# A change to a kernel

A Trainium2 kernel in Tile. Each change is traced through the code before it is run; then its result is given, and at the end why.

## The inputs

From the reference program:

~~~python
D_MODEL = 2048
BATCH = 1
SEQ = 512
DEPTH = 1
CHUNK = 64
PLE_DIM = 256
EPS = 1e-6
A_HEADS = 8
A_HEAD_DIM = 128
A_WIDTH = A_HEADS * A_HEAD_DIM
IDX_HEADS = 16
IDX_DIM = 64
TOPK_MAX = 256
R_HEADS = 8
R_KEY_DIM = 128
R_VAL_DIM = 128
R_WIDTH = R_HEADS * R_VAL_DIM
ROPE_BASE = 10000.0
N_BUCKETS = 32
MAX_DISTANCE = 128
SPLITS = (A_WIDTH, A_WIDTH, A_WIDTH, A_WIDTH,
          IDX_HEADS * IDX_DIM, IDX_DIM, IDX_HEADS,
          R_HEADS * R_KEY_DIM, R_HEADS * R_KEY_DIM,
          R_WIDTH, R_WIDTH,
          D_MODEL, D_MODEL)
IN_WIDTH = int(sum(SPLITS))
SPLIT_POINTS = tuple(int(s) for s in np.cumsum(SPLITS)[:-1])
kernel_name = 'hybrid_dsa_retention_gated_block'
_drawn_inputs = setup_inputs
def setup_inputs(seed: int = 0) -> dict:
    key = jax.random.key(seed)
    ks = jax.random.split(key, 14)
    f32 = jnp.float32
    x = jax.random.normal(ks[0], (BATCH, SEQ, D_MODEL), f32)
    p = jax.random.normal(ks[1], (DEPTH, BATCH, SEQ, PLE_DIM), f32)
    offsets = jax.random.randint(ks[2], (BATCH, 1), 0, 64) * CHUNK
    positions = (offsets + jnp.arange(SEQ)[None, :]).astype(jnp.int32)
    w_in = jax.random.normal(ks[3], (DEPTH, D_MODEL, IN_WIDTH), f32) * D_MODEL ** -0.5
    norm_gain = 1.0 + 0.02 * jax.random.normal(ks[4], (DEPTH, D_MODEL), f32)
    w_a_out = jax.random.normal(ks[5], (DEPTH, A_WIDTH, D_MODEL), f32) * A_WIDTH ** -0.5
    w_b_out = jax.random.normal(ks[6], (DEPTH, R_WIDTH, D_MODEL), f32) * R_WIDTH ** -0.5
    w_o = jax.random.normal(ks[7], (DEPTH, D_MODEL, D_MODEL), f32) * D_MODEL ** -0.5
    ret_gn_gain = 1.0 + 0.02 * jax.random.normal(ks[8], (DEPTH, R_WIDTH), f32)
    w_ple = jax.random.normal(ks[9], (DEPTH, PLE_DIM, D_MODEL), f32) * PLE_DIM ** -0.5
    w_ple_gate = jax.random.normal(ks[10], (DEPTH, D_MODEL, D_MODEL), f32) * D_MODEL ** -0.5
    rel_bias = 0.5 * jax.random.normal(ks[11], (N_BUCKETS, A_HEADS), f32)
    final_gain = 1.0 + 0.02 * jax.random.normal(ks[12], (D_MODEL,), f32)
    return {'x': x, 'p': p, 'positions': positions, 'w_in': w_in, 'norm_gain': norm_gain,
            'w_a_out': w_a_out, 'w_b_out': w_b_out, 'w_o': w_o, 'ret_gn_gain': ret_gn_gain,
            'w_ple': w_ple, 'w_ple_gate': w_ple_gate, 'rel_bias': rel_bias,
            'final_gain': final_gain}
def setup_inputs(seed=0):
    import zlib
    import numpy as np
    out = dict(_drawn_inputs(seed))
    spreads = {}
    factors = {'norm_gain': 4.383, 'ret_gn_gain': 8.0, 'rel_bias': 3.247, 'final_gain': 2.908}
    for name, (base, spread) in spreads.items():
        noise = np.random.default_rng([zlib.crc32(name.encode()), seed]).standard_normal(out[name].shape)
        drawn = base * np.exp(spread * noise) if base else spread * noise
        out[name] = __import__('jax').numpy.asarray(drawn.astype(out[name].dtype))
    for name, factor in factors.items():
        out[name] = (out[name] * factor).astype(out[name].dtype)
    return out
~~~

## The kernel

This version passes the check below. Parts that the changes do not touch are left out, as marked.

~~~python
import collections
import contextlib
import heapq
import math
import concourse.bass as bass
import concourse.tile as tile
from concourse import mybir
F32 = mybir.dt.float32
F32R = mybir.dt.float32r
BF = mybir.dt.bfloat16
I32 = mybir.dt.int32
AF = mybir.ActivationFunctionType
OP = mybir.AluOpType
L = 512
D = 2048
KT = D // 128
NH = 8
NT = L // 128
EPS = 1e-6
NEG = -1e30
TOFF = [0, 128, 384, 768]
JOFF = [0, 512, 1024]
IOFF = [0, 0, 256, 640]
TWO_PI_INV = 1.0 / (2.0 * math.pi)
ROUND = 12582912.0
PI_A, PI_B = 6.25, 0.03125
PI_C = 0.00193500518798828125
PI_D = 2.0 * math.pi - PI_A - PI_B - PI_C
PI_CLAMP = 3.1415925
def block_kernel(tc, xT, pT, posb, posq, w_in, w_v, w_ik, w_a, w_b, w_o, w_ple, w_gate,
# ... lines 31 to 33 left out
    with contextlib.ExitStack() as ctx:
        cp = ctx.enter_context(tc.tile_pool(name="consts", bufs=1))
        up = ctx.enter_context(tc.tile_pool(name="slots", bufs=U_BUFS))
        bp = ctx.enter_context(tc.tile_pool(name="big", bufs=BIG_BUFS))
        wp = ctx.enter_context(tc.tile_pool(name="weights", bufs=W_BUFS))
        sm = ctx.enter_context(tc.tile_pool(name="small", bufs=8))
        pp = ctx.enter_context(tc.tile_pool(name="psum", bufs=8, space=bass.MemoryType.PSUM))
        dp = ctx.enter_context(tc.tile_pool(name="dram", bufs=1, space=bass.MemoryType.DRAM))
        if MANUAL:
            ctx.enter_context(tc.manual_schedule())
        def U(name, dt=F32):
            return up.tile([128, L], dt, name=name, tag="u")
        def B(name, dt=F32):
            return bp.tile([128, 1280], dt, name=name, tag="b")
        def P(name):
            return pp.tile([128, L], F32, name=name, tag="p")
        def S(name, n):
            return sm.tile([128, n], F32, name=name, tag=f"s{n}")
        def tok(t):
            return slice(128 * t, 128 * t + 128)
# ... lines 54 to 57 left out
        unfinished = {}
        state = {"raw": 0, "split": 0, "rate": BG_RATE}
        pool_units = []
        in_raws = set()
        def raw(src, k0, nk, cols, plus=None):
            raws.append((src, k0, nk, cols, plus))
            return len(raws) - 1
        def block(src, chunks, cols=128):
            ids, k0 = [], 0
            for nk in chunks:
                ids.append(len(units))
                units.append((raw(src, k0, nk, cols), None, nk, cols))
                k0 += nk
            return ids
        def block_pair(s1, s2):
            b11, b12, b21, b22 = (s1, 0), (s2, 0), (s1, 8), (s2, 8)
            first = len(units)
            w11 = raw(*b11, 8, 128)
            t = raw(*b12, 8, 128, b22)
            w21, w22 = raw(*b21, 8, 128), raw(*b22, 8, 128)
            for r, plus in ((w11, b12), (t, b11), (w21, None), (w11, None), (t, w21), (t, None), (w22, None)):
                units.append((r, plus, 8, 128))
            return list(range(first, first + 7))
        def view(t, nk, cols):
            return t.rearrange("p a c -> p (a c)")[:, 0:nk * cols].rearrange("p (a c) -> p a c", c=cols)
        def add_block(r, b):
            src, k0 = b
            pool.dma_start(out=raw_tiles[r], in_=src[:, k0:k0 + 8, :], accum_op=OP.add)
        def load_to(n):
            need = max((u[0] for u in units[:n]), default=-1) + 1
            while state["raw"] < need:
# ... lines 89 to 92 left out
                else:
                    t = wp.tile([128, 8, 128], F32, name="wraw", tag="wraw", bufs=RAW_BUFS)
# ... lines 95 to 99 left out
        def split_to(n):
            while state["split"] < min(n, len(units)):
# ... lines 102 to 107 left out
                if i in in_raws:
                    t = wp.tile([128, 2, 512], F32R, name="whl", tag="wraw", bufs=RAW_BUFS)
# ... lines 110 to 112 left out
                else:
                    h, l = (view(wp.tile([128, 8, 128], F32R, name=n, tag=n), nk, cols) for n in ("wh", "wl"))
                act.activation(h, raw, AF.Copy)
                e = pool if nk * cols == 1024 and any(a <= i < b for a, b in pool_units) else dve
                def rest(r=r, plus=plus, e=e, l=l, raw=raw, h=h):
                    if unfinished.pop(r, None) is None:
                        return
                    e.tensor_sub(l, raw, h.bitcast(F32))
                    if isinstance(plus, int):
                        dve.tensor_add(raw, raw, view(raw_tiles[plus], nk, cols))
                    elif plus is not None:
                        add_block(r, plus)
                unfinished[r] = rest
                later(1 if e is dve else 2, rest)
                loaded[i] = (h, l)
                state["split"] += 1
        todo = collections.deque()
        bg = collections.deque()
        soon = []
        tick = [0, 0]
        def later(n, f):
            if n <= 0:
                return f()
            tick[1] += 1
            heapq.heappush(soon, (tick[0] + n, tick[1], f))
        def step():
            tick[0] += 1
            while soon and soon[0][0] <= tick[0]:
                heapq.heappop(soon)[2]()
            f = todo.popleft() if todo else None
            if f is not None:
                f()
            elif bg and tick[0] % state["rate"] == 0:
                bg.popleft()()
        def drain():
            while todo or soon:
                step()
        def ksteps(ids):
            return [(i, k) for i in ids for k in range(units[i][2])]
        def gemms(jobs, ahead=None, order=None, each=None):
# ... lines 153 to 155 left out
            for s in order:
                for ps, seq, (_, w, parts, c, _) in zip(pss, seqs, jobs):
                    i, k = seq[s]
                    if k == 0:
# ... lines 160 to 171 left out
        ALL = slice(0, L)
        def gemm(ids, parts, name, c=ALL, order=None):
            return gemms([(ids, slice(0, 128), parts, c, name)], order=order)[0]
        LO, HI = slice(0, 256), slice(256, 512)
        PRODUCTS = ("a11", "s3", "a12", "s1", "s2", "a22", "s4")
        def gemm_pair(ids, X, done):
            p, v, q, r = (P("ps_" + n) for n in ("p", "v", "q", "r"))
            E = {}
            def copy(n, src):
                E[n] = U(n)
                act.activation(E[n], src, AF.Copy)
            def out(f, x, y, i, c):
                t = U("e_t")
                f(t, x, y)
                done(t[:, LO], t[:, HI], i, c)
            def fourth():
                E["d"] = U("e_d")
                dve.tensor_sub(E["d"], r, E["pv"])
            def fifth():
                copy("e2", p)
                out(dve.tensor_sub, E["d"], E["e2"], 1, HI)
# ... lines 193 to 200 left out
            }
            for n, (i, o) in enumerate(zip(ids, (p, v, q, r, p, v, r))):
                split_to(i + AHEAD)
                load_to(i + AHEAD + LOADS)
# ... lines 205 to 212 left out
        def combos(lo, hi, name, keep=None):
            X = {n: [None] * 8 for n in PRODUCTS}
            T = {}
            def parts(n, k, src):
                t = U(name + n, F32R)
                act.activation(t[:, LO], src, AF.Copy)
                dve.tensor_sub(t[:, HI], src, t[:, LO].bitcast(F32))
                if keep is None:
                    X[n][k] = t
                else:
                    later(2, lambda: sp.dma_start(keep(n, k), t.bitcast(F32)))
            def sums(k):
                x, y = lo(k), hi(k)
                t1, t2 = T[k] = U("t1"), U("t2")
                dve.tensor_sub(t2[:, LO], x[:, LO], x[:, HI])
                dve.tensor_sub(t1[:, LO], x[:, HI], y[:, HI])
                dve.tensor_sub(t1[:, HI], t1[:, LO], x[:, LO])
                dve.tensor_add(t2[:, HI], y[:, LO], t1[:, HI])
            def one(k, i):
# ... lines 232 to 237 left out
                elif i == 2:
                    parts("s1", k, T[k][0][:, LO])
                    parts("s2", k, T[k][0][:, HI])
                else:
                    parts("s4", k, T.pop(k)[1][:, HI])
                    parts("a22", k, hi(k)[:, HI])
            return X, one
        X_STEPS = 4
        K8 = (8, 8)
        col = lambda g, m: w_in[g + m]
        AQ, AK, AZ, IQ, RQ, RK, RZ, GA, GB = 0, 8, 16, 24, 32, 40, 48, 56, 72
        u_ik = block(w_ik, (2, 2, 4, 4, 4), 208)
        u_iq = [None] + [block(col(IQ, m), K8) for m in range(1, 8)]
        u_r, u_rv = [], []
        for h in range(NH):
            if h % 4 == 0:
                u_rv.append(block(w_v[h // 4], (2,) * 8, 512))
            if h < NH - 1:
                u_r.append([block(col(g, h), K8) for g in (RQ, RK)])
            else:
                ids = [block(col(g, h)[:, k:k + 8, :], (8,)) for k in (0, 8) for g in (RQ, RK)]
                u_r.append([ids[0] + ids[2], ids[1] + ids[3]])
        u_rz = [block_pair(col(RZ, h), col(RZ, h + 1)) for h in range(0, NH, 2)]
        u_gb = [block_pair(col(GB, m), col(GB, m + 1)) for m in range(0, 16, 2)]
        u_ga = [block_pair(col(GA, m), col(GA, m + 1)) for m in range(0, 16, 2)]
        u_az = [block_pair(col(AZ, h), col(AZ, h + 1)) for h in range(0, AZ_PAIRED, 2)]
        u_wb = [block(w_b[m], (8,)) for m in range(16)]
        u_a, u_av = [], []
        for h in range(NH):
            if h % 4 == 0:
                u_av.append(block(w_v[2 + h // 4], (2,) * 8, 512))
            u_a.append([block(col(g, h), K8) for g in (AQ, AK)])
        u_az += [block(col(AZ, h), K8) for h in range(AZ_PAIRED, NH)]
        PAIRED = [m + 8 * i for m in range(8) for i in range(2)]
        u_wa = {m: block(w_a[m], (8,)) for m in PAIRED}
# ... lines 273 to 279 left out
        g_sb = cp.tile([128, 40], F32, name="g_sb")
# ... lines 281 to 294 left out
        cs = cp.tile([128, 130], F32, name="cs")
        ident, invf, halfpi = cs[:, 0:128], cs[:, 128:129], cs[:, 129:130]
        pos_i = U("pos_i", I32)
        posq_i = cp.tile([128, 128], I32, name="posq_i")
        tb = cp.tile([128, 65], F32, name="tb")
        ones = cp.tile([128, 128], F32, name="ones")
        dve.memset(ones, 1.0)
        mhalf = cp.tile([128, 16], F32, name="mhalf")
# ... lines 303 to 305 left out
        def rms_acc(src, k, c=ALL):
            sq = U("sq")
            act.activation(sq[:, c], src, AF.Square)
            i = k % 2
            if acc[i] is None:
                acc[i] = sq
            else:
                (pool, dve)[i].tensor_add(acc[i][:, c], acc[i][:, c], sq[:, c])
        warm = U("warm", BF)
        dve.memset(warm, 0.0)
        wact = cp.tile([128, 16], F32, name="wact")
# ... lines 317 to 320 left out
        def x_split(k):
            h = U("hh", F32R)
            l = U("hl", F32R)
            act.activation(h, xs[k], AF.Copy, scale=ng[:, k:k + 1])
            dve.scalar_tensor_tensor(l, xs[k], ng[:, k:k + 1], h.bitcast(F32), op0=OP.mult, op1=OP.subtract)
            hparts.append((h, l))
        def rstd_nat(name, ts=range(NT)):
            ps = P("ps_ms")
            for t in ts:
                pe.matmul(ps[:, t:t + 1], acc[0][:, tok(t)], ones[:, 0:1], start=True, stop=True)
            r = cp.tile([128, NT], F32, name=name)
            c = slice(ts[0], ts[-1] + 1)
            dve.tensor_scalar(r[:, c], ps[:, c], 1.0 / D, EPS, op0=OP.mult, op1=OP.add)
            pool.tensor_tensor(r[:, c], r[:, c], mhalf[:, c], op=OP.pow)
            return r
        def bcast(r, name, ts=range(NT)):
            ps = P("ps_bc")
            for t in ts:
                pe.matmul(ps[:, tok(t)], r[:, t:t + 1].to_broadcast([128, 128]), ident, start=True, stop=True)
            o = U(name)
            c = slice(128 * ts[0], 128 * ts[-1] + 128)
            act.activation(o[:, c], ps[:, c], AF.Copy)
            return o, ps
# ... lines 344 to 353 left out
        for k in range(2, KT):
# ... lines 355 to 357 left out
            if k == 11:
                todo.extend([None] * 5)
        for k in range(KT):
            todo.extend([lambda k=k: rms_acc(xs[k], k), None])
        ps_ikw, ps_iq0 = gemms([(u_ik, slice(0, 80), hparts, ALL, "ps_ikw"),
                                (u_ik, slice(80, 208), hparts, slice(128, L), "ps_iq")], 2)
        def iq_split(ps):
            ta = U("ta", F32R)
            tz = U("tz", F32R)
            act.activation(ta[0:64, 128:], ps[0:64, 128:], AF.Copy)
            act.activation(tz[64:128, 128:], ps[64:128, 128:], AF.Copy)
            dve.tensor_sub(ta[64:128, 128:], ps[0:64, 128:], ta[0:64, 128:].bitcast(F32))
            dve.tensor_sub(tz[0:64, 128:], ps[64:128, 128:], tz[64:128, 128:].bitcast(F32))
            return ta, tz
        R = {}
        kraw = U("kraw")
        act.activation(kraw[:80, :], ps_ikw[:80, :], AF.Copy)
        ix = iq_split(ps_iq0)
        def f_sum():
            dve.tensor_add(acc[0], acc[0], acc[1])
        def f_rnat():
            R["nat"] = rstd_nat("r_nat")
            acc[0] = acc[1] = None
            r2w = cp.tile([128, NT], F32, name="r2w")
            dve.tensor_mul(r2w, R["nat"], R["nat"])
            dve.tensor_scalar(r2w, r2w, 2.0 ** -5, None, op0=OP.mult)
            R["r2w"] = r2w
        wq = cp.tile([128, NT, 16], F32, name="wq")
        def f_keys1():
            ps = P("ps_kn")
            for t in range(NT):
# ... lines 389 to 397 left out
                dve.bn_stats(kst[:, 6 * t:6 * t + 6], kn[:, c])
                dve.bn_aggr(kmv[:, 2 * t:2 * t + 2], kst[:, 6 * t:6 * t + 6])
            krs = S("krs", 4)
            dve.tensor_scalar(krs, kmv.rearrange("p (t c) -> p t c", c=2)[:, :, 1], EPS, None, op0=OP.add)
            pool.tensor_tensor(krs, krs, mhalf[:, 0:NT], op=OP.pow)
            R["k"] = kn, kmv, krs
        def f_keys2():
            kn, kmv, krs = R["k"]
            kd = U("kd")
            for t in range(NT):
                c = slice(128 * t, 128 * t + 64)
                for s in range(2):
                    dve.tensor_scalar(kd[:, 128 * t + 64 * s:128 * t + 64 * s + 64], kn[:, c],
                                      kmv[:, 2 * t:2 * t + 1], krs[:, t:t + 1], op0=OP.subtract, op1=OP.mult)
            R["kd"] = kd
        def f_keys3():
            ps = P("ps_kT")
            for t in range(NT):
                pe.transpose(ps[:, tok(t)], R["kd"][:, tok(t)], ident)
            ikh = U("ikh", F32R)
            ikl = U("ikl", F32R)
            act.activation(ikh, ps, AF.Copy)
            dve.tensor_sub(ikl, ps, ikh.bitcast(F32))
            R["ik"] = ikh, ikl
        relf = U("relf")
        thr = cp.tile([128, 128], F32, name="thr")
        d3 = cp.tile([128, 3, 32], BF, name="d3")
        def f_bcast():
            R["b"] = bcast(R["nat"], "r_b")[0]
        def f_pos():
            rel_i = U("rel_i", I32)
            pool.tensor_tensor(rel_i, pos_i, pos_i[:, 0:1].to_broadcast([128, L]), op=OP.subtract)
            dve.tensor_copy(relf, rel_i)
            pool.tensor_tensor(posq_i, posq_i, pos_i[:, 0:1].to_broadcast([128, 128]), op=OP.subtract)
            dve.tensor_copy(thr, posq_i)
            dve.tensor_scalar(thr, thr, tb[:, 64:65], None, op0=OP.add)
            dl = cp.tile([128, 32], F32, name="dl")
            dve.tensor_sub(dl, tb[:, 0:32], tb[:, 32:64])
            for i in range(3):
                dve.tensor_copy(d3[:, i, :], dl)
                if i < 2:
                    dve.tensor_sub(dl, dl, d3[:, i, :])
        def f_rope1():
            ang = U("ang")
            dve.tensor_copy(ang, pos_i)
            dve.tensor_scalar(ang, ang, invf, None, op0=OP.mult)
            kk = U("kk")
            dve.tensor_scalar(kk, ang, TWO_PI_INV, ROUND, op0=OP.mult, op1=OP.add)
            dve.tensor_scalar(kk, kk, ROUND, None, op0=OP.subtract)
            R["ang"], R["kk"] = ang, kk
        def f_turns(i):
            ang = R["ang"]
            for c in (PI_A, PI_B, PI_C, PI_D)[2 * i:2 * i + 2]:
                dve.scalar_tensor_tensor(ang, R["kk"], -c, ang, op0=OP.mult, op1=OP.add)
            if i:
                dve.tensor_scalar(ang, ang, PI_CLAMP, -PI_CLAMP, op0=OP.min, op1=OP.max)
        def f_rope2():
            ang = R["ang"]
            st = U("st")
            act.activation(st, ang, AF.Sin)
            dve.scalar_tensor_tensor(ang, ang, -1.0, ang, op0=OP.mult, op1=OP.max)
            ct = U("ct")
            act.activation(ct, ang, AF.Sin, scale=-1.0, bias=halfpi)
            R["ct"], R["st"] = ct, st
        def f_rope3():
            ct, st, r_b = R["ct"], R["st"], R["b"]
            dve.tensor_mul(ct, ct, r_b)
            dve.tensor_mul(st[0:64, :], st[0:64, :], r_b[0:64, :])
            dve.scalar_tensor_tensor(st[64:128, :], st[64:128, :], -1.0, r_b[64:128, :], op0=OP.mult, op1=OP.mult)
        N3 = [None] * 3
        todo.extend(N3 * 2 + [f_sum] + N3 + [f_rnat] + N3 * 3 + [f_bcast, None, f_keys1] + N3 * 3 + [f_keys2] + N3 * 2 + [f_keys3] + N3 * 2)
        later(80, f_pos)
        later(96, f_rope1)
        later(104, lambda: f_turns(0))
        later(112, lambda: f_turns(1))
        later(120, f_rope2)
        later(128, f_rope3)
        def index_score(n, lhsT, t):
            ikh, ikl = R["ik"]
            ln = 128 * (t + 1)
            ps = P("ps_is")
            q = lhsT[:, tok(t)]
            pe.matmul(ps[:, :ln], q, ikh[:, :ln], start=True, stop=False)
            pe.matmul(ps[:, :ln], q, ikl[:, :ln], start=False, stop=True)
            rl = U("relu")
            act.activation(rl[:, :ln], ps[:, :ln], AF.Relu)
            if n == 0 and t == 1:
                R["isc"] = B("isc")
            a = R["isc"][:, IOFF[t]:IOFF[t] + ln]
            if n == 0:
                dve.tensor_scalar(a, rl[:, :ln], wq[:, t, n:n + 1], None, op0=OP.mult)
            else:
                dve.scalar_tensor_tensor(a, rl[:, :ln], wq[:, t, n:n + 1], a, op0=OP.mult, op1=OP.add)
        def index_tile(m, ix):
            todo.extend(N3)
            for s in range(2):
                for t in range(1, NT):
                    todo.append(lambda s=s, t=t: index_score(2 * m + s, ix[s], t))
        index_tile(0, ix)
        for m in range(1, 8):
            ix = iq_split(gemm(u_iq[m], hparts, "ps_iq", slice(128, L)))
            index_tile(m, ix)
        mneg = cp.tile([128, 1280], BF, name="mneg")
        def f_masks():
            for t in range(1, NT):
                o = IOFF[t] + 128 * t + 64
                dve.memset(R["isc"][0:64, o:o + 64], -3.2e38)
            dve.memset(mneg[:, 0:128], 0.0)
            dve.memset(mneg[0:64, 64:128], NEG)
        todo.append(f_masks)
        def topk_round(t, last):
            a = R["isc"][:, IOFF[t]:IOFF[t] + 128 * (t + 1)]
            m8 = S("m8", 8)
            dve.max(m8, a)
            dve.match_replace(out=a, in_to_replace=m8, in_values=a, imm_value=-3.39e38)
            if last:
                dve.tensor_scalar(mneg[:, TOFF[t]:TOFF[t] + 128 * (t + 1)], a, -3.3e38, NEG,
                                  op0=OP.is_gt, op1=OP.mult)
        scr = dp.tile([NH, 128, 1280], F32, name="scr")
        bias_e = {}
        def bias_mask(g, j):
            ln = 128 * (g // 8 + 1)
            if j == 0:
                mk = bp.tile([128, 2560], BF, name="mk", tag="b")
                bias_e[g] = [mk[:, L * i:L * i + L] for i in range(4)]
            q = 4 * g + j
            dve.tensor_scalar(bias_e[g][j][:, :ln], relf[:, :ln], thr[:, q:q + 1], None, op0=OP.is_ge)
        def bias_mm(g):
            t = g // 8
            ln = 128 * (t + 1)
            ps = P("ps_bias")
            for i in range(3):
                for j in range(4):
                    pe.matmul(ps[32 * j:32 * j + 32, :ln], d3[:, i, :], bias_e[g][j][:, :ln], start=(i == 0),
                              stop=(i == 2), tile_position=(0, 32 * j))
            e = U("bev")
            act.activation(e[:, :ln], ps[:, :ln], AF.Copy)
            r0 = 16 * (g % 8)
            dst = bass.AP(tensor=scr.tensor, offset=scr.offset + r0 * 1280 + TOFF[t],
                          ap=[[1280, 16], [128 * 1280, NH], [1, ln]])
            act.dma_start(dst, e[:, :ln])
        hd = dp.tile([56, 128, L], F32, name="hd")
        x_at = {(n, k): hd[8 * i + k] for i, n in enumerate(PRODUCTS) for k in range(8)}
        xn = {}
        def xn_load(k):
            for i in (k, k + 8):
                xn[i] = U("xn")
                sp.dma_start(xn[i], xT[:, i, :])
        def xn_norm(k):
            for i in (k, k + 8):
                dve.scalar_tensor_tensor(xn[i], xn[i], ng[:, i:i + 1], R["b"], op0=OP.mult, op1=OP.mult)
        _, h_step = combos(lambda k: xn[k], lambda k: xn[k + 8], "h", lambda n, k: x_at[n, k])
        bg.append(lambda: xn_load(0))
        for k in range(8):
            if k < 7:
                bg.append(lambda k=k: xn_load(k + 1))
            bg.append(lambda k=k: xn_norm(k))
            bg.extend([lambda k=k, i=i: h_step(k, i) for i in range(X_STEPS)])
        for r in range(16):
            for t in range(1, NT):
# ... lines 558 to 564 left out
        def split(src, name, lag=0):
            h = U(name + "h", F32R)
            l = U(name + "l", F32R)
            later(lag, lambda: act.activation(h, src, AF.Copy))
            later(lag and lag + 1, lambda: dve.tensor_sub(l, src, h.bitcast(F32)))
            return h, l
        def three(o, lhs, rhs, cl, cr):
            pe.matmul(o, lhs[0][:, cl], rhs[0][:, cr], start=True, stop=False)
            pe.matmul(o, lhs[0][:, cl], rhs[1][:, cr], start=False, stop=False)
            pe.matmul(o, lhs[1][:, cl], rhs[0][:, cr], start=False, stop=True)
        def values(ids, name):
            pss = [P("ps_vn") for _ in range(NT)]
            seq = ksteps(ids)
            for s, (i, k) in enumerate(seq):
                if k == 0:
                    split_to(i + AHEAD)
                    load_to(i + AHEAD + LOADS)
                h, l = loaded[i]
                a, b = hparts[s]
                for t in range(NT):
                    pe.matmul(pss[t], a[:, tok(t)], h[:, k], start=(s == 0), stop=False)
                    pe.matmul(pss[t], a[:, tok(t)], l[:, k], start=False, stop=False)
                    pe.matmul(pss[t], b[:, tok(t)], h[:, k], start=False, stop=(s == KT - 1))
                    step()
            vs = [U(name) for _ in range(NT)]
            for t in range(NT):
                act.activation(vs[t], pss[t], AF.Copy, scale=R["nat"][:, t:t + 1])
            return vs
        def flip(dst, src, n, pairs):
            d = dst[:, 0:128 * n].rearrange("p (t q) -> p t q", q=128)
            f = src[:, 0:128 * n].rearrange("p (t q) -> p t q", q=128)
            for i in pairs:
                a, b = divmod(i, 4)
                dve.transpose(out=d[32 * a:32 * a + 32, :, 32 * b:32 * b + 32],
                              in_=f[32 * b:32 * b + 32, :, 32 * a:32 * a + 32])
        yd, bd, zd = (dp.tile([NH, 128, L], F32, name=n) for n in ("yd", "bd", "zd"))
        def rotate(ps):
            a = U("ra")
            b = U("rb")
            ct, st = R["ct"], R["st"]
            dve.tensor_mul(a, ps, ct)
            dve.tensor_mul(b[0:64, :], ps[64:128, :], st[64:128, :])
            dve.tensor_mul(b[64:128, :], ps[0:64, :], st[0:64, :])
            dve.tensor_add(a, a, b)
            return a
        def retention_head(h, vs):
# ... lines 611 to 613 left out
            sp.dma_start(dect[:, 0:257], dec[:, h, :])
            if h < NH - 1:
                pq = gemm(u_r[h][0], hparts, "ps_rq")
            else:
                i = u_r[h][0][0]
                split_to(i + 4)
                load_to(i + 11)
                x_load(X_AHEAD)
                pq, pk = gemms([(u, slice(0, 128), hparts, ALL, n) for u, n in zip(u_r[h], ("ps_rq", "ps_rk"))],
                               ahead=3, each=lambda s: x_load(2))
            sq = rotate(pq)
            qd = U("qd")
            later(5, lambda: pool.tensor_mul(
                qd[:, 0:384].rearrange("p (t q) -> p t q", t=3), sq[:, 128:].rearrange("p (t q) -> p t q", t=3),
                dect[:, None, 128:256].to_broadcast([128, 3, 128])))
            if h < NH - 1:
                pk = gemm(u_r[h][1], hparts, "ps_rk")
            sk = rotate(pk)
            E = {}
            def scores():
                ps = P("ps_rs")
                for t in range(NT):
                    pe.matmul(ps[:, tok(t)], sk[:, tok(t)], sq[:, tok(t)], start=True, stop=True)
                at = U("at")
                dve.tensor_mul(at.rearrange("p (t q) -> p t q", t=NT), ps.rearrange("p (t q) -> p t q", t=NT),
                               dect[:, None, 0:128].to_broadcast([128, NT, 128]))
                E["at"] = at
            def turn(src, n):
                ps = P("ps_t")
                for t in range(n):
                    pe.transpose(ps[:, tok(t)], src[:, tok(t)], ident)
                return ps[:, 0:128 * n]
            def keys(i):
                if i == 0:
                    E["pk"] = turn(sk, 3)
                else:
                    E["kn"] = U("kn")
                    act.activation(E["kn"][:, 0:384], E["pk"], AF.Copy, scale=dect[:, 256:257])
            def states():
                ps = P("ps_kv")
                for t in range(3):
                    pe.matmul(ps[:, tok(t)], E["kn"][:, tok(t)], vs[t][:, hc], start=True, stop=True)
                st = U("state")
                act.activation(st[:, 0:128], ps[:, 0:128], AF.Copy)
                for t in (1, 2):
                    dve.scalar_tensor_tensor(st[:, tok(t)], st[:, tok(t - 1)], g128, ps[:, tok(t)],
                                             op0=OP.mult, op1=OP.add)
                E["s"] = st
            def values_out(t):
                if t == 0:
                    E["py"] = P("ps_y")
                    E["st"] = S("gst", 24)
                    E["mv"] = S("gmv", 8)
                o = E["py"][:, tok(t)]
                pe.matmul(o, E["at"][:, tok(t)], vs[t][:, hc], start=True, stop=(t == 0))
                if t:
                    pe.matmul(o, qd[:, tok(t - 1)], E["s"][:, tok(t - 1)], start=False, stop=True)
            def norm():
                st, mv, py = E["st"], E["mv"], E["py"]
                for t in range(NT):
                    dve.bn_stats(st[:, 6 * t:6 * t + 6], py[:, tok(t)])
                for t in range(NT):
                    dve.bn_aggr(mv[:, 2 * t:2 * t + 2], st[:, 6 * t:6 * t + 6])
                rs = S("grs", 4)
                dve.tensor_scalar(rs, mv.rearrange("p (t c) -> p t c", c=2)[:, :, 1], EPS, None, op0=OP.add)
                pool.tensor_tensor(rs, rs, mhalf[:, 0:NT], op=OP.pow)
                E["rs"] = rs
            def scale():
                mv, rs = E["mv"], E["rs"]
                yn = U("yn")
                for t in range(NT):
                    dve.tensor_scalar(yn[:, tok(t)], E["py"][:, tok(t)], mv[:, 2 * t:2 * t + 1], rs[:, t:t + 1],
                                      op0=OP.subtract, op1=OP.mult)
                E["yn"] = yn
            def back(i):
                if i == 0:
                    E["pt"] = turn(E["yn"], NT)
                else:
                    E["yT"] = U("yT")
                    act.activation(E["yT"], E["pt"], AF.Copy, scale=gn[:, h:h + 1])
                    later(2, lambda: sp.dma_start(yd[h], E["yT"]))
            todo.extend([None] * 5)
            todo.extend([scores, lambda: keys(0), None, lambda: keys(1)] + [None] * 3 + [states, None, None])
            todo.extend([lambda t=t: values_out(t) for t in range(NT)])
            todo.extend([None, norm] + [None] * 5 + [scale] + [None] * 5 + [lambda: back(0), None, lambda: back(1)])
        Xh = {n: [None] * 8 for n in PRODUCTS}
        x_wanted = collections.deque((n, k) for n in PRODUCTS for k in range(8))
        def x_load(count):
            while x_wanted and count:
                n, k = x_wanted.popleft()
                Xh[n][k] = U("h" + n, F32R)
                sp.dma_start(Xh[n][k].bitcast(F32), x_at[n, k])
                count -= 1
        for h in range(NH):
            if h % 4 == 0:
                rv = values(u_rv[h // 4], "rv")
            retention_head(h, rv)
        for i in range(len(x_wanted)):
            later(4 + 2 * i, lambda: x_load(1))
        hparts.clear()
        state["rate"] = BG_RATE2
        sgb, sga, mbs = (dp.tile([16, 128, L], F32, name=n) for n in ("sgb", "sga", "mbs"))
        def gate_pair(ids, func, finish):
            t = B("go")
            outs = [t[:, 0:512], t[:, 512:1024]]
            have = [0, 0]
            def done(c0, c1, i, q):
                o = outs[i]
                dve.tensor_add(o[:, q], c0, c1)
                have[i] += 1
                if have[i] == 2:
                    later(1, lambda: (act.activation(o, o, func), finish(i, o)))
            gemm_pair(ids, Xh, done)
        def to(dst):
            return lambda i, o: act.dma_start(dst[i], o)
        for n, u in enumerate(u_rz):
            y = B("y2")
            def b_out(i, o, y=y, n=n):
                pool.tensor_mul(o, o, y[:, L * i:L * i + L])
                pool.dma_start(out=bd[2 * n + i], in_=o)
            def y_load(y=y, n=n):
                for i in range(2):
                    sp.dma_start(y[:, L * i:L * i + L], yd[2 * n + i])
            later(16 if n else 0, y_load)
            gate_pair(u, AF.Silu, b_out)
        for us, dst in ((u_gb, sgb), (u_ga, sga)):
            for n, u in enumerate(us):
                gate_pair(u, AF.Sigmoid, to(dst[2 * n:2 * n + 2]))
        bparts = []
        def b_load(h):
            t = U("bk")
            sp.dma_start(t, bd[h])
            later(4, lambda: bparts.append(split(t, "b")))
        for n in range(AZ_PAIRED // 2):
            if n == AZ_PAIRED // 2 - 1:
                todo.extend([None] * 20)
                for h in range(NH):
                    todo.extend([lambda h=h: b_load(h)] + [None] * 3)
            gate_pair(u_az[n], AF.Silu, to(zd[2 * n:2 * n + 2]))
        def x_again(k):
            xs[k] = U("xk")
            sp.dma_start(xs[k], xT[:, k, :])
            later(5, lambda: x_split(k))
        state["rate"] = 2
        todo.extend([f for k in range(KT) for f in (lambda k=k: x_again(k), None, None, None)])
        for m in range(16):
            s = U("sg")
            sp.dma_start(s, sgb[m])
            pw = gemm(u_wb[m], bparts, "ps_w")
            dve.tensor_mul(s, pw, s)
            later(4, lambda m=m, s=s: sp.dma_start(mbs[m], s))
        drain()
        oTs = []
        def attention_head(h, vs):
            hc = slice(128 * (h % 4), 128 * (h % 4) + 128)
            bm = B("bm")
            sp.dma_start(bm, scr[h])
            pool.tensor_add(bm, bm, mneg)
            ps = gemm(u_a[h][0], hparts, "ps_aq")
            q = U("aq")
            dve.scalar_tensor_tensor(q, ps, 128.0 ** -0.5, R["b"], op0=OP.mult, op1=OP.mult)
            qs = split(q, "aq", 1)
            ps = gemm(u_a[h][1], hparts, "ps_ak")
            k = U("ak")
            dve.tensor_mul(k, ps, R["b"])
            ks = split(k, "ak", 1)
            mx = S("mx", 4)
            sums = S("sums", 4)
            E = {}
            def logits(t):
                ln = 128 * (t + 1)
                ps = P("ps_l")
                if t:
                    three(ps[:, :ln], qs, ks, tok(t), slice(0, ln))
                else:
                    pe.matmul(ps[:, :ln], q[:, tok(t)], k[:, 0:ln], start=True, stop=True)
                lg = bm[:, TOFF[t]:TOFF[t] + ln]
                dve.tensor_tensor_reduce(out=lg, in0=ps[:, :ln], in1=lg, scale=1.0, scalar=-3e38,
                                         op0=OP.add, op1=OP.max, accum_out=mx[:, t:t + 1])
            def values_split():
                vh, vl = U("avh", F32R), U("avl", F32R)
                for j in range(NT - 1):
                    act.activation(vh[:, tok(j)], vs[j][:, hc], AF.Copy)
                for j in range(NT - 1):
                    dve.tensor_sub(vl[:, tok(j)], vs[j][:, hc], vh[:, tok(j)].bitcast(F32))
                E["v"] = vh, vl
            def exps():
                nm = S("nm", 4)
                dve.tensor_scalar(nm, mx, -1.0, None, op0=OP.mult)
                for t in range(NT):
                    lg = bm[:, TOFF[t]:TOFF[t] + 128 * (t + 1)]
                    act.activation(lg, lg, AF.Exp, bias=nm[:, t:t + 1], accum_out=sums[:, t:t + 1])
            def normalize():
                ri = S("ri", 4)
                dve.reciprocal(ri, sums)
                E["pn"] = B("pn")
                pn = E["pn"].rearrange("p (a c) -> p a c", c=128)
                for t in range(NT):
                    n = min(t + 1, 3)
                    src = bm[:, TOFF[t]:TOFF[t] + 128 * n].rearrange("p (a c) -> p a c", c=128)
                    dve.tensor_scalar(pn[:, t:t + 3 * n - 2:3, :], src, ri[:, t:t + 1], None, op0=OP.mult)
                dve.tensor_scalar(pn[:, 7, :], bm[:, 1152:1280], ri[:, 3:4], None, op0=OP.mult)
            def turn(i):
                if i < 8:
                    flip(bm, E["pn"], 10, (2 * i, 2 * i + 1))
                    return
                if i == 8:
                    E["p"] = B("pth", F32R), B("ptl", F32R)
                pth, ptl = E["p"]
                c = slice(0, 512) if i % 2 == 0 else slice(512, 1280)
                if i < 10:
                    act.activation(pth[:, c], bm[:, c], AF.Copy)
                else:
                    dve.tensor_sub(ptl[:, c], bm[:, c], pth[:, c].bitcast(F32))
            seq = [(0, 0, 0)] + [(a, b, j) for j in range(1, NT - 1) for a, b in ((0, 0), (0, 1), (1, 0))] \
                + [(0, 0, 3), (0, 1, 0), (1, 0, 0)]
            def outs(n):
# ... lines 831 to 833 left out
                for i in range(3 * n, min(3 * n + 3, len(seq))):
                    a, b, j = seq[i]
                    if j == NT - 1:
                        pe.matmul(po[:, 384:], vs[j][:, hc], bm[:, 896:1024], start=False, stop=False)
                    else:
                        pe.matmul(po[:, 128 * j:], E["v"][a][:, tok(j)], E["p"][b][:, JOFF[j]:JOFF[j] + L - 128 * j],
                                  start=(i == 0), stop=(i == len(seq) - 1))
                if n == 3:
                    oT = U("oT")
                    act.activation(oT, po, AF.Copy)
                    oTs.append(oT)
            todo.extend([None] * 2 + [values_split])
            todo.extend([lambda t=t: logits(t) for t in range(NT)])
            todo.extend([exps] + [None] * 6 + [normalize])
            todo.extend([None] + [lambda i=i: turn(i) for i in range(8)] + [None] * 4)
            todo.extend([lambda i=i: turn(i) for i in range(8, 12)] + [None, None])
            todo.extend([lambda n=n: outs(n) for n in range(4)])
        aparts = [None] * NH
        def a_kept(h):
            z = U("z")
            sp.dma_start(z, zd[h])
            later(24, lambda: dve.tensor_mul(z, z, oTs[h]))
            def parts():
                aparts[h] = split(z, "a")
            later(25, parts)
        for h in range(NH):
            if h % 4 == 0:
                state["rate"] = 1
                av = values(u_av[h // 4], "av")
                while bg:
                    bg.popleft()()
            if h >= NH - AZ_PAIRED:
                a_kept(h - NH + AZ_PAIRED)
            attention_head(h, av)
        def gated(uz, o):
            ps = gemm(uz, hparts, "ps_z")
            z = U("z")
            dve.tensor_mul(z, ps, R["b"])
            later(1, lambda: act.activation(z, z, AF.Silu))
            later(2, lambda: pool.tensor_mul(z, z, o()))
            return split(z, "a", 4)
        for h in range(AZ_PAIRED, NH):
            aparts[h] = gated(u_az[h - AZ_PAIRED // 2], lambda h=h: oTs[h])
        drain()
        merged = {}
        Xm, x_step = combos(lambda k: merged[k], lambda k: merged[k + 8], "m")
        for m in PAIRED:
# ... lines 881 to 888 left out
            if m >= 8:
                todo.extend([lambda k=m - 8, i=i: x_step(k, i) for i in range(X_STEPS)])
        rt = {}
        rparts = [None] * 16
        pparts = []
        def r_split(m):
            rparts[m] = split(rt[m], "r", 1)
        for m in range(8):
            if m < 5:
                x2 = B("x2")
                xc = x2[:, 0:512], x2[:, 512:1024]
            else:
                xc = U("x1"), U("x2")
            for i in range(2):
                sp.dma_start(xc[i], xT[:, m + 8 * i, :])
                rt[m + 8 * i] = xc[i]
            def done(c0, c1, i, q, xc=xc):
                dve.tensor_add(xc[i][:, q], xc[i][:, q], c0)
                dve.tensor_add(xc[i][:, q], xc[i][:, q], c1)
            if m == 7:
                todo.extend([None] * 24)
                for k in range(2):
                    t = U("pk")
                    sp.dma_start(t, pT[:, k, :])
                    todo.append(lambda t=t: pparts.append(split(t, "p", 1)))
                todo.extend([None] * 20)
            gemm_pair(u_d[m], Xm, done)
        R_ORDER = [k + 8 * i for i in range(2) for k in range(7)] + [7, 15]
        todo.extend([lambda k=k: r_split(k) for k in R_ORDER])
        pws = []
        for m in range(MF):
# ... lines 920 to 940 left out
        def residual(m):
            if m < 6:
                y = U("y")
            else:
                if m % 2 == 0:
                    ypair[m // 2] = B("y2")
                y = ypair[m // 2][:, L * (m % 2):L * (m % 2) + L]
            h, l = rparts[m]
            pool.tensor_add(y, h.bitcast(F32), l.bitcast(F32))
            ys.append(y)
        def finish_y(m, s, pw, c):
            y = ys[m]
            dve.tensor_mul(s[:, c], pw[:, c], s[:, c])
            dve.tensor_add(y[:, c], y[:, c], s[:, c])
            rms_acc(y[:, c], m, c)
            act.activation(y[:, c], y[:, c], AF.Copy, scale=fg[:, m:m + 1])
        for m in range(MF):
            pw = pws[m]
            pg = gemm(u_e[m], rparts, "ps_pg", order=R_ORDER if m == 0 else None)
            s = U("sg")
            act.activation(s, pg, AF.Sigmoid)
            residual(m)
            finish_y(m, s, pw, ALL)
        r3 = cp.tile([128, 3], F32, name="r3")
        def b_sum():
            dve.tensor_add(acc[0], acc[0], acc[1])
        def b_rms():
            ps = P("ps_mb")
            pe.matmul(ps[:, 0:1], acc[0][:, C3], ones[:, 0:1], start=True, stop=True)
            dve.tensor_scalar(r3[:, 2:3], ps[:, 0:1], 1.0 / D, EPS, op0=OP.mult, op1=OP.add)
        def turn_r():
            ps = P("ps_rn")
            for j in range(4):
                pe.transpose(ps[:, tok(j)], ys[MF + j][:, C3], ident)
            act.activation(rn, ps, AF.Copy)
        todo.extend([lambda j=j: residual(MF + j) for j in range(4)])
        todo.extend([None] * 6 + [b_sum] + [None] * 5 + [b_rms, None, None, turn_r])
        def wide(ids, parts, pss, ms, natural):
            seq = ksteps(ids)
            for s, (i, k) in enumerate(seq):
# ... lines 981 to 983 left out
                h, l = loaded[i]
                c = C3 if natural else A
                a, b = parts[s][0][:, c], parts[s][1][:, c]
                first, last = s == 0, s == len(seq) - 1
                for ps, j in zip(pss, ms):
                    if natural:
                        pe.matmul(ps, a, h[:, k], start=first, stop=False)
                        pe.matmul(ps, a, l[:, k], start=False, stop=False)
                        pe.matmul(ps, b, h[:, k], start=False, stop=last)
                    else:
                        pe.matmul(ps[:, A], h[:, k, tok(j)], a, start=first, stop=False)
                        pe.matmul(ps[:, A], h[:, k, tok(j)], b, start=False, stop=False)
# ... lines 996 to 1001 left out
            act.activation(sg[j][:, A], pgs[j][:, A], AF.Sigmoid)
        for j in range(4):
            pw = P("ps_pw")
            wide(u_t[1], pparts, [pw], [j], False)
            y = ys[MF + j]
            dve.tensor_mul(sg[j][:, A], pw[:, A], sg[j][:, A])
            (pool if j % 2 else dve).tensor_add(y[:, A], y[:, A], sg[j][:, A])
            act.activation(sg[j][:, A], y[:, A], AF.Square)
        for j in range(4):
            dve.tensor_add(acc[0][:, A], acc[0][:, A], sg[j][:, A])
            y = ys[MF + j]
            act.activation(y[:, A], y[:, A], AF.Copy, scale=fg[:, MF + j:MF + j + 1])
        F = {}
        def a_rms():
            F["ra"] = rstd_nat("ra", range(3))
        def a_bc():
            F["ba"] = bcast(F["ra"], "ba", range(3))
        def a_out(m):
            e, b = (pool, F["ba"][0]) if m in (0, 3, 6, 9, 12) else (dve, F["ba"][1])
            e.tensor_mul(ys[m][:, A], ys[m][:, A], b[:, A])
            if m < 6:
                sp.dma_start(out[:, m, A], ys[m][:, A])
            elif m % 2:
                t = ypair[m // 2][:, 0:2 * L].rearrange("p (a c) -> p a c", a=2)
                o = out[:, m - 1:m + 1, A] if m < MF else out_a[:, m - MF - 1:m - MF + 1, :]
                sp.dma_start(o, t[:, :, A])
        todo.extend([None] * 5 + [a_rms] + [None] * 3 + [a_bc])
        todo.extend([lambda m=m: (a_out(m), a_out(m + 1)) for m in range(0, 16, 2)])
        pg, pw = P("ps_tg"), P("ps_tw")
        wide(u_t[0], rparts, [pg], [0], True)
        s = U("sg")
        act.activation(s, pg, AF.Sigmoid)
        wide(u_t[1], pparts, [pw], [0], True)
        drain()
        sq = U("sq")
        for i in range(2):
            c = slice(256 * i, 256 * i + 256)
            dve.tensor_mul(s[:, c], pw[:, c], s[:, c])
            dve.tensor_add(s[:, c], s[:, c], rn[:, c])
            act.activation(sq[:, c], s[:, c], AF.Square, accum_out=r3[:, i:i + 1])
        e = r3[:, 2:3]
        for k in range(2):
            dve.scalar_tensor_tensor(e, r3[:, k:k + 1], 1.0 / D, e, op0=OP.mult, op1=OP.add)
        rl = cp.tile([128, 1], F32, name="rl")
        pool.tensor_tensor(rl, e, mhalf[:, 0:1], op=OP.pow)
        dve.tensor_mul(s, s, fgn)
        bb = [P("ps_b3") for _ in range(2)]
        for b in bb:
            pe.matmul(b[:, 0:128], rl.to_broadcast([128, 128]), ident, start=True, stop=True)
        act.activation(s, s, AF.Copy, scale=rl)
        sp.dma_start(out_b, s)
        b3 = U("b3")
        act.activation(b3[:, 0:128], bb[0][:, 0:128], AF.Copy)
        for q in range(MF // 4):
            o = U("yo")
            for i in range(4):
                m = 4 * q + i
                if i == 3:
                    pool.tensor_mul(o[:, tok(i)], ys[m][:, C3], b3[:, 0:128])
                else:
                    dve.tensor_mul(o[:, tok(i)], ys[m][:, C3], bb[1][:, 0:128])
            sp.dma_start(out[:, 4 * q:4 * q + 4, C3], o.rearrange("p (a c) -> p a c", a=4))
MF = 12
U_BUFS = 65
BIG_BUFS = 5
W_BUFS = 4
RAW_BUFS = 7
IN_RAWS = 2
AHEAD = 4
LOADS = 5
BG_RATE = 3
BG_RATE2 = 24
X_AHEAD = 10
AZ_PAIRED = 4
WARM = 10
MANUAL = True
THR = [None, -90, -63, -45, -31, -22, -15, -11, -7, -6, -5, -4, -3, -2, -1, 0,
       1, 2, 3, 4, 5, 6, 7, 8, 12, 16, 23, 32, 46, 64, 91]
ROW = [15, 14, 13, 12, 11, 10, 9, 8, 7, 6, 5, 4, 3, 2, 1, 0,
       17, 18, 19, 20, 21, 22, 23, 24, 25, 26, 27, 28, 29, 30, 31]
def _layout(x, p, positions, w_in, norm_gain, w_a_out, w_b_out, w_o, ret_gn_gain,
            w_ple, w_ple_gate, rel_bias, final_gain):
    import numpy as np
    f32 = np.float32
    def tiles(w, c=128):
        k, n = w.shape
        return np.ascontiguousarray(w.reshape(k // 128, 128, n // c, c).transpose(2, 1, 0, 3))
    def chans(v):
        return v.reshape(-1, 128).T
    w = np.asarray(w_in)[0]
    o = {}
    o["xT"] = np.ascontiguousarray(np.asarray(x)[0].T.reshape(KT, 128, L).transpose(1, 0, 2))
    o["pT"] = np.ascontiguousarray(np.asarray(p)[0, 0].T.reshape(2, 128, L).transpose(1, 0, 2))
    pos = np.asarray(positions)[0]
    o["posb"] = np.ascontiguousarray(np.broadcast_to(pos[None, :], (128, L)))
    o["posq"] = np.ascontiguousarray(np.repeat(pos.reshape(128, 4).T, 32, axis=0))
    o["w_in"] = np.concatenate([tiles(w[:, a:b]) for a, b in
                                ((0, 2048), (3072, 5120), (5200, 7248), (8272, 13392))])
    o["w_v"] = np.concatenate([tiles(w[:, a:a + 1024], 512) for a in (7248, 2048)])
    o["w_ik"] = np.ascontiguousarray(
        np.concatenate([w[:, 5120:5200], w[:, 4096:4224]], axis=1).reshape(KT, 128, 208).transpose(1, 0, 2))
    o["w_a"] = tiles(np.asarray(w_a_out)[0])
    o["w_b"] = tiles(np.asarray(w_b_out)[0])
    o["w_o"] = tiles(np.asarray(w_o)[0])
    o["w_ple"] = np.ascontiguousarray(
        np.asarray(w_ple)[0].reshape(2, 128, 16, 128).transpose(1, 2, 0, 3).reshape(128, 32, 128))
    o["w_gate"] = tiles(np.asarray(w_ple_gate)[0])
    o["w_gt"] = tiles(np.asarray(w_ple_gate)[0][:, 1536:], 512)
    o["w_pt"] = tiles(np.asarray(w_ple)[0][:, 1536:], 512)
    o["fgb"] = np.ascontiguousarray(np.broadcast_to(np.asarray(final_gain)[None, 1536:], (128, 512)))
    tab = np.asarray(rel_bias)
    t = np.zeros((128, 65), f32)
    for q in range(4):
        for b in range(31):
            t[32 * q + b, 8 * q:8 * q + 8] = tab[ROW[b]]
            if b:
                t[32 * q + b, 32 + 8 * q:40 + 8 * q] = tab[ROW[b - 1]]
        t[32 * q:32 * q + 32, 64] = [-1e9] + THR[1:] + [1e9]
    o["tab"] = t
    o["gains"] = np.ascontiguousarray(np.concatenate(
        [chans(np.asarray(norm_gain)[0]), chans(np.asarray(final_gain)), chans(np.asarray(ret_gn_gain)[0])], axis=1))
    c = np.zeros((128, 130), f32)
    c[:, :128] = np.eye(128)
    c[:, 128] = np.tile((10000.0 ** (-np.arange(64) / 64.0)).astype(f32), 2)
    c[:, 129] = math.pi / 2
    o["cst"] = c
    s = np.arange(128)[:, None]
    q = np.arange(128)[None, :]
    dec = np.zeros((128, NH, 257))
    for h in range(NH):
        g = math.log(1.0 - 2.0 ** (-5.0 - h))
        dec[:, h, :128] = np.where(q // 64 >= s // 64, np.exp(g * np.abs(q - s)), 0.0) * 128.0 ** -0.5
        dec[:, h, 128:256] = np.exp(g * (q + 1.0))
        dec[:, h, 256] = np.exp(g * (127.0 - s[:, 0])) * 128.0 ** -0.5
    o["dec"] = dec.astype(f32)
    return o
OUTS = {"y": (128, MF, L), "ya": (128, 16 - MF, 384), "yb": (128, 512)}
def _assemble(y, ya, yb):
    import numpy as np
    def rows(t):
        return t.transpose(2, 1, 0).reshape(t.shape[2], -1)
    last = np.concatenate([rows(ya), yb])
    return np.concatenate([rows(y), last], axis=1)[None]
def kernel(**inputs):
# ... lines 1146 to 1150 left out
    args = [nc.dram_tensor(n, a.shape, mybir.dt.from_np(a.dtype), kind="ExternalInput").ap()
            for n, a in arrays.items()]
    for n, shape in OUTS.items():
        args.append(nc.dram_tensor(n, shape, F32, kind="ExternalOutput").ap())
# ... lines 1155 to 1159 left out
~~~

## The check

Each version is built for the chip and then run in the instruction-level simulator with its race detector on. The run must end, and the outputs must be finite and agree with the reference within bounds. A version can fail by a data race, a semaphore race, a deadlock, NaN or inf, wrong values, a read of memory that it has not written, or a refusal by the build. The simulator fills memory that was never written with NaN and refuses most reads of bytes that still belong to an earlier tile. Tile gives a tile its slot at its first write; tiles of one tag take their slots in the order in which the code first writes them, while other ready work may be reordered; a deadlock over slots is found when the kernel is built.

## Change 1, to the kernel above

~~~diff
--- before.py
+++ after.py
@@ -465,7 +465,7 @@
             dve.tensor_mul(st[0:64, :], st[0:64, :], r_b[0:64, :])
             dve.scalar_tensor_tensor(st[64:128, :], st[64:128, :], -1.0, r_b[64:128, :], op0=OP.mult, op1=OP.mult)
         N3 = [None] * 3
-        todo.extend(N3 * 2 + [f_sum] + N3 + [f_rnat] + N3 * 3 + [f_bcast, None, f_keys1] + N3 * 3 + [f_keys2] + N3 * 2 + [f_keys3] + N3 * 2)
+        todo.extend(N3 * 3 + [f_sum] + N3 * 3 + [f_rnat] + N3 * 3 + [f_bcast, None, f_keys1] + N3 * 3 + [f_keys2] + N3 * 2 + [f_keys3] + N3 * 2)
         later(80, f_pos)
         later(96, f_rope1)
         later(104, lambda: f_turns(0))
@@ -692,10 +692,13 @@
                     E["yT"] = U("yT")
                     act.activation(E["yT"], E["pt"], AF.Copy, scale=gn[:, h:h + 1])
                     later(2, lambda: sp.dma_start(yd[h], E["yT"]))
-            todo.extend([None] * 5)
-            todo.extend([scores, lambda: keys(0), None, lambda: keys(1)] + [None] * 3 + [states, None, None])
-            todo.extend([lambda t=t: values_out(t) for t in range(NT)])
-            todo.extend([None, norm] + [None] * 5 + [scale] + [None] * 5 + [lambda: back(0), None, lambda: back(1)])
+            at = (24, 26, 30, 38, 44, 46, 48, 50, 54, 66, 78, 82) if h == NH - 1 else \
+                (8, 9, 11, 15, 18, 19, 20, 21, 23, 27, 32, 34) if h % 4 == 0 else \
+                (6, 7, 9, 13, 16, 17, 18, 19, 21, 26, 32, 34)
+            for n, f in zip(at, (scores, lambda: keys(0), lambda: keys(1), states,
+                                 *(lambda t=t: values_out(t) for t in range(NT)), norm, scale,
+                                 lambda: back(0), lambda: back(1))):
+                later(n, f)
         Xh = {n: [None] * 8 for n in PRODUCTS}
         x_wanted = collections.deque((n, k) for n in PRODUCTS for k in range(8))
         def x_load(count):
@@ -709,7 +712,7 @@
                 rv = values(u_rv[h // 4], "rv")
             retention_head(h, rv)
         for i in range(len(x_wanted)):
-            later(4 + 2 * i, lambda: x_load(1))
+            later(20 + 2 * i, lambda: x_load(1))
         hparts.clear()
         state["rate"] = BG_RATE2
         sgb, sga, mbs = (dp.tile([16, 128, L], F32, name=n) for n in ("sgb", "sga", "mbs"))
@@ -1069,7 +1072,7 @@
 IN_RAWS = 2
 AHEAD = 4
 LOADS = 5
-BG_RATE = 3
+BG_RATE = 4
 BG_RATE2 = 24
 X_AHEAD = 10
 AZ_PAIRED = 4
~~~

### Trace

1. The hunks in order.
 - `todo.extend(N3 * 3 + [f_sum] + N3 * 3 + [f_rnat] ...)`: three more empty entries before `f_sum`, six more before `f_rnat`. It touches the times of `acc`, `R["nat"]`, `R["b"]`, `wq` and `R["ik"]`, and the lives of the `ta`/`tz` tiles (tag "u").
 - The tail of `retention_head`: twelve functions move from the `todo` queue to `later(n, f)` with three tables of ticks. It touches "u" tiles (`at`, `kn`, `state`, `yn`, `yT`), PSUM tag "p" and DRAM `yd`.
 - `later(20 + 2 * i, lambda: x_load(1))`, formerly `4 + 2 * i`: the "u" tiles of `Xh`.
 - `BG_RATE` 3 to 4: the pace of `bg`.
 No shape, operand, engine or pool size changes.

2. Hunk 1, counted in `step()` ticks from the `extend`, ignoring any leftover of the 32 `rms_acc` entries, which shifts all alike. Old positions: `f_sum` 7, `f_rnat` 11, `f_bcast` 21, `f_keys1` 23, `f_keys2` 33, `f_keys3` 40. New positions: 10, 20, 30, 32, 42, 49, ending at 55. Does a reader on a fixed timer now come first? `f_rope3` reads `R["b"]` at `later(128)`, and `f_bcast` sits at 30. Even with all 32 entries left over it would be 62. Closed.

3. `index_score` reads `wq` and `R["ik"]`, set by `f_keys1` and `f_keys3`. All are in the same FIFO `todo`, with `index_tile(0, ix)` appended after the extend, so the order holds. `f_masks` is appended after every score. `xn_norm` reads `R["b"]` from `bg`, which runs only when `todo` is empty (`elif bg`), so after `f_bcast`.

4. Does the delay of 9 ticks overfill the 65 "u" slots? A tick per k-step is assumed here, since the body of `gemms` is partly left out. Tile m's `ta`/`tz` exist from about tick 16m, and their scores end near 55 + 9(m+1). At tick 64, tiles 0 to 4 are live: 10 slots. With 32 `hparts`, `pos_i`, `ikh`, `ikl`, `r_b` and one `relu` the sum is 47. The margin is wide.

5. Hunk 2, the names. The zip has 12 ticks, and its functions are `scores`, two `keys`, `states`, four `values_out`, `norm`, `scale` and two `back`: also 12, so none is dropped. The new local `at` does not collide with `at = U("at")`, which is local to `scores`. `turn(src, n)` has its own `n`, `values_out` is bound through `t=t`, and `h` is the argument. Each head has its own `E`.

6. Order within a head. The table (6, 7, 9, 13, 16, 17, 18, 19, 21, 26, 32, 34) is rising, as are the other two. The heap is keyed by `(tick[0] + n, tick[1])`, so each `E` key is set before it is read: `E["at"]` at 6 before 16, `E["pk"]` at 7 before 9, `E["s"]` at 13 before 17, `E["rs"]` at 21 before 26, `E["pt"]` at 32 before 34. `qd` is written by `later(5, ...)`, set before the tail (before the second gemm in heads 0 to 6), and first read by `values_out(1)` at 17, 19 or 46. Closed.

7. The `todo` queue is now empty through retention, so `bg` runs among the heads. Is `x_at` written before `x_load` reads it? `bg` begins with 1 + 7 + 8 + 32 = 48 combo entries. Before head 7 there are about 64 + 128 + 64 + 96 = 352 ticks, less a few for leftover index work, and at rate 4 some 85 entries run. The 48 are done near tick 200, and the `later(2, ...)` stores two ticks on. Formerly each tail held `todo` for 35 of a head's 32 ticks and blocked `bg` nearly throughout, so the new order gives more room here, not less.

8. Do combos now overlap the heads beyond 65 "u" slots? The base is 32 `hparts`, 4 `rv`, and `relf`, `r_b`, `ct`, `st`: 40. Combos add 4 `xn`, `t1`, `t2` and about 3 parts: 49. A head's tail plus the next head's front at tick 16 holds `qd`, `at`, `state`, `sq`, `rb` and perhaps `dect` (its allocation is left out): about 55. At head 7's start, `x_load(X_AHEAD)` adds 10 while combos are gone. This fits.

9. Head 7 and hunk 3. After its gemms, which load 10 + 2·16 = 42 `Xh` tiles if `each` fires once per k, 14 remain, at ticks 20 to 46. Live at tick 40: `Xh` 53, `relf`, `r_b`, 4 `rv`, `qd`, `at`, `state`: 62. `gemm_pair` then holds `e_d`, `e2` and `e_t`: 65, and perhaps one more if `e_pv` lives on (lines left out). This is at the limit.

10. Would an overflow there be a cycle? A blocked `e_t` on VectorE, or a blocked `x_load` on the SP queue, needs a release. The next is `rv[0]` by `values_out(0)` on the PE at tick 44. Its inputs `E["at"]` (tick 24) and `rv[0]` are written already, `states` of tick 38 being done with `rv[0]`. The PE's products before tick 44 use `Xh` entries up to index 43, whose load was emitted at tick 22, and weights split several units ahead. Entry 55 is loaded at tick 46 and wanted near tick 55, after all four `values_out` (44 to 50) in PE order. The Trainium skill says MATMULs start and complete in program order. An overflow would therefore be a wait that ends.

11. PSUM, 8 banks. In the `values` call before head 4, `pss` holds 4 while head 3's tail holds at most `ps_rs` with `ps_t`, or `ps_y`, plus a short `ps_bias`: 7. For head 7, `p, v, q, r` hold 4, `ps_y` one from tick 44 to 66, and a transpose or a bias bank one or two; at tick 56 the next pair's `p` starts as the old pair's finished banks fall free. This stays within 8. In `values_out` the matmul with `start=True` and its follower are issued together, so no other start falls between them in that bank. The Trainium skill says `first_mm` clears the bits of the whole bank but not the data, so finished slices keep their values.

12. `yd` order. Head 7 stores at 82 + 2 = 84. The load of `yd[7]` belongs to n = 3, after three pairs of about 56 ticks plus 16: near 184. `yd[6]` is stored early in head 7's tail or before. `y_load` for n = 0 reads heads 0 and 1, finished long since.

13. Hunk 4. Entries of `bg` that are left go out at rates 24, 2 and 1, and then `while bg: bg.popleft()()` precedes `attention_head(0)`, the first reader of `scr` and of the finished `mneg`. In the "b" pool, `isc` or up to two `mk`, with `y2` and `go`, hold about 4 of 5 slots during the gates, and nothing but `isc` or `mk` during retention.

14. Weighing: names, order, DRAM producers and PSUM all close. The riskiest spot is the "u" count near tick 40 after head 7, at or about 65. It is closed by `values_out` at 44 to 50, which releases `rv`, `at`, `qd` and `state` without needing any blocked tile. Some residue stays with the hidden lines of `gemms` and `gemm_pair`. The forecast is that the version passes.

Verdict before the run: it passes the check (chance of passing: 85 in 100).

### Result

The version passed the check. It also gave the right result on a Trainium2 chip.

## Why change 1 passed

A near version deadlocked:

~~~text
DeadlockException: Deadlock detected!
Tile kn_3935 (needed by I-3936, InstActivation from kernel.py::651) is waiting for a slot of tag 'u' of pool 'slots' (bufs=65); all of that tag's slots are held by at_3904, dect_3493, ha11_3500, ha11_3502, ha11_3504, ha11_3506, ha11_3508, ha11_3510, ha11_3512, ha11_3514, ha12_3579, ha12_3581, ha12_3594, ha12_3596, ha12_3604, ha12_3606, ha12_3625, ha12_3627, ha22_3770, ha22_3772, ha22_3819, ha22_3827, ha22_3833, ha22_3848, ha22_3854, ha22_3860, hs1_3639, hs1_3641, hs1_3668, hs1_3670, hs1_3680, hs1_3682, hs1_3704, hs1_3706, hs2_3714, hs2_3716, hs2_3732, hs2_3734, hs2_3742, hs2_3744, hs2_3755, hs [cut]
[cut]
~~~

From that version to this one:

~~~diff
--- before.py
+++ after.py
@@ -713,5 +713,5 @@
             retention_head(h, rv)
         for i in range(len(x_wanted)):
-            later(4 + 2 * i, lambda: x_load(1))
+            later(20 + 2 * i, lambda: x_load(1))
         hparts.clear()
         state["rate"] = BG_RATE2
~~~

The place where the near version stuck is `E["kn"] = U("kn")` in head 7, at tick 30 of its table. Until `states` (38) and `values_out` (44 to 50) run, `rv`, `at` and `qd` hold "u" slots. `states` reads `kn`, `values_out(1)` to `values_out(3)` read the state made from it, and `values_out(0)`, which reads only `at` and `rv[0]`, is queued behind `states` on the PE. `dect` is last read by the very instruction that writes `kn`. `Xh` tiles stay held through the gate products. So `kn` must get its slot before the remaining `x_load` calls fill the tag.

`later(20 + 2 * i, lambda: x_load(1))` does this. Of the 14 late loads only those at 20, 22, 24, 26 and 28 precede `kn`; the one at tick 30 was queued later. With 42 loaded before, 47 `Xh` tiles stand. Adding `relf`, `r_b`, four `rv`, `qd`, `at` and `dect` gives 56 of 65, before any `gemm_pair` copy.

The near version's `4 + 2 * i` puts 13 loads before `kn`: 55, and with the same nine 64. One more, likely a `gemm_pair` copy, fills the tag. Its message names `kn_3935` waiting, with `at_3904`, `dect_3493` and `Xh` tiles as holders; the list is cut, so `relf`, `r_b`, `rv` and `qd` are counted from the code, and the last holder is only likely. The rule comes from the message and the stated slot rule: a tile waits for a slot whose holders are freed only by work that needs that tile or is queued behind work that does.

The trace in hindsight. The forecast was right. Steps 9 and 10 decided it: they counted "u" slots after head 7 and asked whether an overflow could be a cycle, but only near tick 40, with `kn` already consumed. They never tested `kn` at tick 30, where the near version stuck, nor what the old `4 + 2 * i` would have done, so the count there, 56 before `kn` without `gemm_pair` copies, was never made. Two printed statements are false. Step 3 says that `bg` runs only when `todo` is empty, but `step()` also reaches `elif bg` on a tick that pops a `None`. For the same reason step 7 is wrong that the old tails blocked `bg` nearly throughout: 23 of their 35 entries were `None`. What the two steps had to show still holds, because `bg` is filled only after the seven index gemms, well past `f_bcast` by the trace's tick count, and its 48 combo entries end well before head 7. Steps 8, 9 and 10 leaned on left-out lines of `retention_head`, `gemms` and `gemm_pair`. The message settles that `dect` is a "u" tile, and the id gap from `ha22_3772` to `ha22_3819` fits 42 early loads. The pass settles that any overflow near tick 40 is no deadlock.

To carry over. When consumers of a shared slot tag are delayed, count the slots at the first write of each intermediate tile whose use frees the older ones, and check that long-lived prefetches scheduled before it leave it a slot.
